# A change to a kernel

A Trainium2 kernel in raw Bass. Each change is traced through the code before it is run; then its result is given, and at the end why.

## The inputs

From the reference program:

~~~python
D_MODEL = 4096
BATCH = 1
SEQ = 256
DEPTH = 1
N_MIXERS = 2
N_ATTN_LAYERS = (DEPTH + N_MIXERS - 1) // N_MIXERS
N_POOL_LAYERS = DEPTH // N_MIXERS
HEAD_DIM = 128
N_HEADS = D_MODEL // HEAD_DIM
N_KV = 8
GROUP = N_HEADS // N_KV
Q_W = N_HEADS * HEAD_DIM
KV_W = N_KV * HEAD_DIM
ATTN_IN_W = 2 * Q_W + 2 * KV_W
WINDOW = 128
BLOCK = 128
ATTN_SCALE = HEAD_DIM ** -0.5
POOL_EXPAND = 2
POOL_W = POOL_EXPAND * D_MODEL
POOL_WINDOWS = (2, 4, 8, 16)
N_POOL_GROUPS = len(POOL_WINDOWS)
POOL_GW = POOL_W // N_POOL_GROUPS
PLE_DIM = 256
EPS = 1e-6
kernel_name = "hybrid_swa_pool_ple_encoder"
_drawn_inputs = setup_inputs
def setup_inputs(seed: int = 0) -> dict:
    key = jax.random.key(seed)
    ks = jax.random.split(key, 16)
    f32 = jnp.float32
    nrm = lambda k, shape, s: jax.random.normal(k, shape, f32) * s
    return {
        "x": nrm(ks[0], (BATCH, SEQ, D_MODEL), 1.0),
        "p": nrm(ks[1], (DEPTH, BATCH, SEQ, PLE_DIM), 1.0),
        "norm_g": 1.0 + nrm(ks[2], (DEPTH, D_MODEL), 0.02),
        "attn_w_in": nrm(ks[3], (N_ATTN_LAYERS, D_MODEL, ATTN_IN_W), D_MODEL ** -0.5),
        "attn_q_norm_g": 1.0 + nrm(ks[4], (N_ATTN_LAYERS, HEAD_DIM), 0.02),
        "attn_k_norm_g": 1.0 + nrm(ks[5], (N_ATTN_LAYERS, HEAD_DIM), 0.02),
        "attn_sink": nrm(ks[6], (N_ATTN_LAYERS, N_HEADS), 0.5),
        "attn_w_out": nrm(ks[7], (N_ATTN_LAYERS, Q_W, D_MODEL), Q_W ** -0.5),
        "pool_w_in": nrm(ks[8], (N_POOL_LAYERS, D_MODEL, 2 * POOL_W), D_MODEL ** -0.5),
        "pool_w_grp": nrm(ks[9], (N_POOL_LAYERS, N_POOL_GROUPS, POOL_GW, POOL_GW), POOL_GW ** -0.5),
        "pool_scale": 1.0 + nrm(ks[10], (N_POOL_LAYERS, POOL_W), 0.1),
        "pool_w_out": nrm(ks[11], (N_POOL_LAYERS, POOL_W, D_MODEL), POOL_W ** -0.5),
        "ple_norm_g": 1.0 + nrm(ks[12], (DEPTH, D_MODEL), 0.02),
        "ple_w_gate": nrm(ks[13], (DEPTH, D_MODEL, D_MODEL), D_MODEL ** -0.5),
        "ple_w_proj": nrm(ks[14], (DEPTH, PLE_DIM, D_MODEL), PLE_DIM ** -0.5),
    }
def setup_inputs(seed=0):
    import zlib
    import numpy as np
    out = dict(_drawn_inputs(seed))
    spreads = {}
    factors = {'norm_g': 8.0,
     'attn_q_norm_g': 8.0,
     'attn_k_norm_g': 8.0,
     'attn_sink': 5.96,
     'ple_norm_g': 64.0,
     'p': 3.717,
     'ple_w_gate': 5.554,
     'ple_w_proj': 3.706}
    for name, (base, spread) in spreads.items():
        noise = np.random.default_rng([zlib.crc32(name.encode()), seed]).standard_normal(out[name].shape)
        drawn = base * np.exp(spread * noise) if base else spread * noise
        out[name] = __import__('jax').numpy.asarray(drawn.astype(out[name].dtype))
    for name, factor in factors.items():
        out[name] = (out[name] * factor).astype(out[name].dtype)
    return out
~~~

## The kernel

This version passes the check below. Parts that the changes do not touch are left out, as marked.

~~~python
import concourse.bass as bass
from concourse import mybir
from contextlib import ExitStack
from dataclasses import dataclass
F32 = mybir.dt.float32
F32R = mybir.dt.float32r
I32 = mybir.dt.int32
ALU = mybir.AluOpType
ACT = mybir.ActivationFunctionType
X_AXIS = mybir.AxisListType.X
P = 128
SEQ = 256
D_MODEL = 4096
TOK = SEQ // P
KT = D_MODEL // P
N = 512
HEAD_DIM = 128
N_KV = 8
GROUP = 4
KV_W = N_KV * HEAD_DIM
Q_W = D_MODEL
PLE = 256
PLE_T = PLE // P
# ... lines 24 to 28 left out
RING = 4
AHEAD = RING
G_Q0 = 4
G_Z = lambda c: 5 + 2 * c
G_OUT = G_Z(N_KV - 1) + 1
NOUT = D_MODEL // N
PAIRS = NOUT // 2
# ... lines 36 to 38 left out
N_EXT = QUADS // 2 - 1
X_CHUNKS, Z_CHUNKS, Y_CHUNKS = (4, 6), (6, 8), (1, 4)
OUT_OPS, GATE_OPS = 12, 8
P1, P6, P5, P7 = 4, 5, 6, 7
# ... lines 43 to 56 stand in the diff
    pair: int
    pos: int
# ... lines 59 to 124 left out
        q.raw = min((0, 2, RING), key=lambda r: raw_free[r + 1])
# ... lines 126 to 131 left out
def encoder_layer(nc, x, xT, pT, norm_gT, w_in, q_gT, k_gT, sink, w_out, ple_gT, w_gate, w_proj, out):
    x = x[0]
    w_in, w_out, w_gate, w_proj, out = w_in[0], w_out[0], w_gate[0], w_proj[0], out[0]
    ctx = ExitStack()
    with ctx:
        def sb(name, shape, dt=F32):
            return ctx.enter_context(nc.sbuf_tensor(name, shape, dt))
        def sem(name):
            return ctx.enter_context(nc.semaphore(name))
        aT_hi = sb("aT_hi", [P, KT, SEQ], F32R)
        aT_lo = sb("aT_lo", [P, KT, SEQ], F32R)
        with ExitStack() as under:
            stage = under.enter_context(nc.sbuf_tensor("stage", [P, KT * SEQ], F32))
        sb("stage_low", [P, 4096])
        wp_hi, wp_lo = (sb(name, [P, PLE_T, N], F32R)[:, :, :] for name in ("wp_hi", "wp_lo"))
        ext_stage = sb("ext_stage", [P, 2, 1024], F32R)
        stage4 = stage[:, :].rearrange("q (c h n) -> q c h n", c=8, h=2)
        nextT = stage[:, :].rearrange("q (j t) -> q j t", t=SEQ)
        nextT4 = stage[:, :].rearrange("q (c a t) -> q c a t", a=4, t=SEQ)
        raw = sb("raw", [P, RING, 2 * N])
        w_hi = sb("w_hi", [P, RING, 2 * N], F32R)
        w_lo = sb("w_lo", [P, RING, 2 * N], F32R)
# ... lines 154 to 156 left out
        PT_hi, PT_lo = sb("PT_hi", [P, TOK, GROUP * P], F32R), sb("PT_lo", [P, TOK, GROUP * P], F32R)
# ... lines 158 to 169 left out
        ext_hi, ext_lo = sb("ext_hi", [P, N_EXT, 3, P], F32R), sb("ext_lo", [P, N_EXT, 3, P], F32R)
        sb("arena_mid", [P, 3328])
        ext_arena = sb("ext_arena", [P, 2, 1024], F32R)
# ... lines 173 to 177 left out
        S = at(5632, 1024).rearrange("q (h s) -> q h s", h=GROUP)
# ... lines 179 to 189 left out
        wp0_raw = [cc[:, b, :].rearrange("q (a n) -> q a n", a=PLE_T) for b in range(2)]
        u = at(9472, 512)
# ... lines 192 to 204 stand in the diff
            return copy_at.get(g, copy_at[G_Q0])
        def tile(t, b):
            return cc[:, t, b * N:(b + 1) * N]
        def pj(t, b):
            return stage4[:, 2 * t + b, 0, :]
        def x1r(m, t, b):
            return T[:, b, :] if (m, t) == (PAIRS - 1, 1) else stage4[:, b, 1, :]
# ... lines 212 to 228 left out
        bank = [ctx.enter_context(nc.psum_tensor(f"bank{i}", [P, N], F32)) for i in range(8)]
        acc = [bank[0:2], bank[2:4]]
        raw_in = [sem(f"raw_in{i}") for i in range(RING)]
# ... lines 232 to 238 stand in the diff
        ident_zero, ident_ready = sem("ident_zero"), sem("ident_ready")
        iota_ready, dist_f, dist_neg = sem("iota_ready"), sem("dist_f"), sem("dist_neg")
# ... lines 241 to 248 left out
        kv_hi, kv_lo = sem("kv_hi"), sem("kv_lo")
# ... lines 250 to 261 left out
        wp_in = [sem(f"wp_in{b}") for b in range(2)]
        wp_top, wp_split, proj_ps, pj_out = sem("wp_top"), sem("wp_split"), sem("proj_ps"), sem("pj_out")
# ... lines 264 to 270 stand in the diff
        raw_in += [sem(f"raw_in{k}") for k in (4, 5)]
        def pair_quads(s, m):
# ... lines 273 to 279 left out
        def _(sp):
            def load(h, i, w, col):
                if not (isinstance(h, int) and h < RING):
                    sp.wait_ge(lo_done, h - (RING - 1))
                src = w[2 * P * i:2 * P * (i + 1), bass.ds(col, N)].rearrange("(a q) n -> q a n", q=P)
                dst = raw[:, i % RING, :].rearrange("q (a n) -> q a n", a=2)
                sp.dma_start(dst, src).then_inc(raw_in[i % RING], 16)
# ... lines 287 to 289 left out
            def load_x(j, n, landed):
                src = xT[P * j:P * (j + n), :].rearrange("(j q) t -> q j t", q=P)
                sp.dma_start(nextT[:, j:j + n, :], src).then_inc(landed, 16)
            def load_keys(j):
                if j >= RING:
                    sp.wait_ge(lo_done, j - (RING - 1))
                sp.dma_start(raw[:, j % RING, :], w_in[P * j:P * (j + 1), Q_W:Q_W + KV_W]).then_inc(raw_in[j % RING], 16)
# ... lines 297 to 302 stand in the diff
            load_keys(2)
            sp.wait_ge(raw_in[1], 16)
            for j in range(3, KT):
                load_keys(j)
                if j in X_AFTER:
                    k = X_AFTER.index(j) + 1
# ... lines 309 to 316 left out
            def load_quad(q):
                w = w_out if q.stage == OUT else w_gate
                if q.pair == 0 and q.raw == RING:
                    sp.wait_ge(conv_lo, QUADS * (q.stage + 1))
                for h in range(2):
                    sp.wait_ge(lo_done, q.raw_free[h])
# ... lines 323 to 326 left out
                    else:
                        col = (2 * q.pair + b) * N
                        src = w[j * P:(j + 2) * P, col:col + N].rearrange("(a q) n -> q a n", q=P)
                        dst = dst.rearrange("q (a n) -> q a n", a=2)
                    sp.dma_start(dst, src).then_inc(raw_in[q.raw + h], 16)
# ... lines 332 to 345 left out
            def load_x1r(m, t):
# ... lines 347 to 352 left out
                else:
                    sp.wait_ge(out_ready, 4 * m + 2 * t)
                src = out[t * P:(t + 1) * P, m * 2 * N:(m + 1) * 2 * N].rearrange("q (b n) -> q b n", b=2)
                dst = T[:, 0:2, :] if (m, t) == (PAIRS - 1, 1) else stage4[:, 0:2, 1, :]
                sp.dma_start(dst, src).then_inc(x1r_in, 16)
            def store(m):
                sp.wait_ge(out_ready, 4 * m + 4)
                sp.dma_start(out[:, m * 2 * N:(m + 1) * 2 * N].rearrange("(t q) n -> q t n", q=P), cc).then_inc(out_stored, 16)
            for k, q in enumerate(loads):
# ... lines 362 to 369 left out
                elif n == 4 and s == GATE and m == 0:
                    sp.wait_ge(spilled, 16 * PAIRS)
                    sp.wait_ge(x1_tp, NOUT)
                    sp.wait_ge(x1_sq, 4 * PAIRS)
# ... lines 374 to 379 left out
                elif n == 13 and s == GATE:
                    load_x1r(m, 0)
                    if m < PAIRS - 1:
                        sp.wait_ge(wp_split, 2 * m + 2)
                        for b in range(2):
# ... lines 385 to 394 stand in the diff
            pool.wait_ge(ident_zero, 1)
# ... lines 396 to 427 left out
        def _(act):
            def hi_half(g, i):
                act.wait_ge(raw_in[i % RING], g * (16 * HALVES // RING) + 16 * (i // RING + 1))
                if not (isinstance(g, int) and g == 0 and i < RING):
                    act.wait_ge(pe_half, g * HALVES + (i - RING + 1))
                nc.scalar.activation(w_hi[:, i % RING, :], raw[:, i % RING, :], ACT.Copy).then_inc(hi_done, 1)
            def hi_seven(g, i, n):
                act.wait_ge(raw_in[i % RING], g * (16 * HALVES // RING) + 16 * (i // RING + 1))
                act.wait_ge(pe_half, g * HALVES + (i - RING + 1))
                nc.scalar.activation(w_hi[:, i % RING, B256:], raw[:, i % RING, B256:], ACT.Copy).then_inc(hi_done, 1)
                act.wait_ge(sum_step, n * 3 + 3)
                nc.scalar.activation(slot_hi[SEVEN_SLOT[i]], T7.rearrange("q k n -> q (k n)"), ACT.Copy)\
                  .then_inc(sum_hi, 1)
            def scaled_x(i):
                act.wait_ge(xT_lo, HALVES)
                for j in (2 * i, 2 * i + 1):
# ... lines 444 to 452 stand in the diff
            def scale_sums(g, n):
# ... lines 454 to 456 left out
                nc.scalar.activation(both[:, 0, B256:], copy7(g)[:, 0:B256], ACT.Copy, scale=r[:, 0:1])
                nc.scalar.activation(both[:, 0, 0:B256], both[:, 0, 0:B256], ACT.Copy, scale=r[:, 0:1])
# ... lines 459 to 465 stand in the diff
                act.wait_ge(x_landed[i // 2], 16)
                for jj in range(2):
                    j = 2 * i + jj
                    last = nc.scalar.activation(aT_hi[:, j, :], nextT[:, j, :], ACT.Copy, scale=g1T[:, j:j + 1])
                last.then_inc(xT_hi, 1)
            def x_squares(m):
# ... lines 472 to 474 left out
                nc.scalar.activation(xT_sq[m % 2], nextT[:, 8 * m:8 * m + 8, :], ACT.Square).then_inc(sq_ready, 1)
# ... lines 476 to 527 left out
            def ext_hi_part(s, chunks, count):
                lo, hi = chunks
# ... lines 530 to 539 left out
            def s1_hi(s):
                q = pair_quads(s, 0)[7]
                act.wait_ge(pe_half, ends(q, 1))
                lo, hi = Y_CHUNKS
# ... lines 544 to 590 left out
            def gate_sigmoids(m):
                for (t, b), op in (((0, 0), 1), ((0, 1), 4), ((1, 0), 7), ((1, 1), 8)):
                    act.wait_ge(evac, evac_base(GATE, m) + op)
                    nc.scalar.activation(tile(t, b), tile(t, b), ACT.Sigmoid, scale=r[:, t:t + 1]).then_inc(gate_ready, 1)
            def wp_hi_part(m, b):
                act.wait_ge(wp_in[b], 16 * m + 16)
                if m == 0:
                    q = pair_quads(OUT, PAIRS - 1)[QUADS - 1]
                    act.wait_ge(pe_half, ends(q, 1))
                    nc.scalar.activation(wp0_hi[b], wp0_raw[b], ACT.Copy).then_inc(wp_top, 1)
                else:
                    act.wait_ge(proj_ps, 2 * m + b)
                    act.wait_ge(conv_lo, 2 * QUADS)
                    nc.scalar.activation(wp_hi, wp_raw[b], ACT.Copy).then_inc(wp_top, 1)
            def pj_copy(m, b):
                act.wait_ge(proj_ps, 2 * m + b + 1)
                act.wait_ge(gated, 4 * m)
# ... lines 608 to 613 left out
            def first_tiles():
                act.wait_ge(x_first, 16)
                nc.scalar.activation(aT_hi[:, 0, :], nextT[:, 0, :], ACT.Copy, scale=g1T[:, 0:1]).then_inc(first_xhi, 1)
                act.wait_ge(w_first, 16)
                nc.scalar.activation(w_hi[:, 0, 0:N], raw[:, 0, 0:N], ACT.Copy).then_inc(first_hi, 1)
                act.wait_ge(raw_in[0], 16)
# ... lines 620 to 626 stand in the diff
                for j in (2 * i, 2 * i + 1):
                    hi_half(j // HALVES, j % HALVES)
# ... lines 629 to 636 left out
            for g in (2, 3, 4):
                for i in range(HALVES):
                    if g >= G_V1 and i in seven_steps(g):
                        hi_seven(g, i, seven_nth(g, i))
                    else:
                        hi_half(g, i)
                    if i == 8 and g <= 3:
                        k_transposed(g - 2)
                    elif i == 7 and g == 4:
# ... lines 646 to 655 stand in the diff
                        copy_products(g, g * HALVES + seven_steps(g)[-1] + 1)
            def attention(c, i):
                if i == 0:
                    scale_sums(G_Q0, c + 1)
# ... lines 660 to 673 left out
                elif i == 2:
                    z_sigmoid(c)
# ... lines 676 to 688 stand in the diff
                    if i == 5:
                        halve_bias(c)
                    elif i == 9:
# ... lines 692 to 697 stand in the diff
                attention(c, i)
                if i >= AHEAD:
                    if i < AHEAD + 8:
                        convert_hi(i - AHEAD, G_Z(c), go_T, (i - AHEAD) // 2 + 1)
# ... lines 702 to 741 left out
            for s in (OUT, GATE):
                for m in range(PAIRS):
                    for q in pair_quads(s, m):
                        pos = q.pos
                        for h in range(q.units):
# ... lines 747 to 795 left out
                            if s == GATE and (pos, h) == (14, 1):
                                if m < PAIRS - 1:
                                    wp_hi_part(m + 1, 0)
# ... lines 799 to 807 stand in the diff
                dve.wait_ge(hi_done, g * HALVES + (i + 1))
                nc.vector.tensor_tensor(w_lo[:, i % RING, :], raw[:, i % RING, :],
                                        w_hi[:, i % RING, :].bitcast(F32), ALU.subtract).then_inc(lo_done, 1)
            def sums_seven(g, i, n):
                dve.wait_ge(raw_in[i % RING], g * (16 * HALVES // RING) + 16 * (i // RING + 1))
                if not (isinstance(n, int) and n == 0):
                    dve.wait_ge(sum_lo, n)
                b = raw[:, i % RING, :].rearrange("q (k n) -> q k n", k=4)
                nc.vector.tensor_tensor(T7[:, 1:3, :], b[:, 1:3, :], b[:, 0:1, :].to_broadcast([P, 2, B256]), ALU.subtract)\
                  .then_inc(sum_step, 1)
                dve.wait_ge(sum_step, n * 3 + 1)
                nc.vector.tensor_tensor(T7[:, 0, :], b[:, 2, :], T7[:, 1, :], ALU.add).then_inc(sum_step, 1)
                dve.wait_ge(sum_step, n * 3 + 2)
                nc.vector.tensor_tensor(T7[:, 3, :], b[:, 3, :], T7[:, 0, :], ALU.subtract).then_inc(sum_step, 1)
            def lo_seven(g, i, n):
                dve.wait_ge(hi_done, g * HALVES + (i + 1))
                nc.vector.tensor_tensor(w_lo[:, i % RING, B256:], raw[:, i % RING, B256:],
                                        w_hi[:, i % RING, B256:].bitcast(F32), ALU.subtract).then_inc(lo_done, 1)
                dve.wait_ge(sum_hi, n + 1)
                nc.vector.tensor_tensor(slot_lo[SEVEN_SLOT[i]], T7.rearrange("q k n -> q (k n)"),
                                        slot_hi[SEVEN_SLOT[i]].bitcast(F32), ALU.subtract).then_inc(sum_lo, 1)
            def comb_x(i, n):
                dve.wait_ge(x_scaled, n + 1)
                a11, a21 = nextT[:, 2 * i, 0:P], nextT[:, 2 * i, P:2 * P]
                a12, a22 = nextT[:, 2 * i + 1, 0:P], nextT[:, 2 * i + 1, P:2 * P]
                nc.vector.scalar_tensor_tensor(a22, a21, -1.0, a22, ALU.mult, ALU.subtract).then_inc(comb_own, 1)
                dve.wait_ge(comb_own, 3 * n + 1)
                nc.vector.tensor_tensor(a21, a11, a21, ALU.subtract).then_inc(comb_own, 1)
                dve.wait_ge(comb_own, 3 * n + 2)
                nc.vector.scalar_tensor_tensor(a11, a22, -1.0, a11, ALU.mult, ALU.subtract).then_inc(comb_own, 1)
                dve.wait_ge(comb_own, 3 * n + 3)
# ... lines 839 to 847 stand in the diff
                dve.wait_ge(sum_lo, sevens)
                nc.vector.tensor_tensor(both[:, 1, 0:B256], bank[7][:, 0:B256], p1, ALU.add).then_inc(p_sums, 1)
                dve.wait_ge(p_sums, n * 4 + 1)
                nc.vector.tensor_tensor(both[:, 1, B256:], bank[7][:, B256:], both[:, 1, 0:B256], ALU.add).then_inc(p_sums, 1)
                nc.vector.tensor_tensor(both[:, 0, 0:B256], both[:, 1, 0:B256], p5, ALU.add).then_inc(p_sums, 1)
                dve.wait_ge(p_sums, n * 4 + 3)
                nc.vector.tensor_tensor(both[:, 1, 0:B256], both[:, 1, B256:], p5, ALU.add).then_inc(p_sums, 1)
            nc.vector.memset(kc_hi[:, :].bitcast(F32), 0.0).then_inc(warm_ready, 1)
# ... lines 856 to 858 left out
            nc.vector.scalar_tensor_tensor(dist, dist, -1.0, dist, ALU.mult, ALU.min).then_inc(dist_neg, 1)
# ... lines 860 to 875 left out
            nc.vector.tensor_tensor(w_lo[:, 0, 0:N], raw[:, 0, 0:N], w_hi[:, 0, 0:N].bitcast(F32), ALU.subtract)\
              .then_inc(first_lo, 1)
            dve.wait_ge(hi_done, 1)
            nc.vector.tensor_tensor(w_lo[:, 0, N:2 * N], raw[:, 0, N:2 * N], w_hi[:, 0, N:2 * N].bitcast(F32),
# ... lines 880 to 886 stand in the diff
                    last = x_low(j)
                last.then_inc(xT_lo, 1)
                for j in (2 * i, 2 * i + 1):
                    lo_half(j // HALVES, j % HALVES)
                if i in SQUARE_STEPS:
                    add_squares(SQUARE_STEPS.index(i))
# ... lines 893 to 910 left out
            def qk_squares(g):
                dve.wait_ge(acc_free, g + 1)
                flat = qk.rearrange("q t n -> q (t n)")
                nc.vector.tensor_tensor(squares, flat, flat, ALU.mult).then_inc(qk_sq, 1)
# ... lines 915 to 930 left out
            nc.vector.tensor_scalar(nsink[:, :], nsink[:, :], -1.0, None, ALU.mult).then_inc(nsink_ready, 1)
            for g in (2, 3, 4):
                e = g - 2
                for i in range(HALVES):
# ... lines 935 to 952 left out
                    elif i == 6 and g <= 3:
                        dve.wait_ge(qk_rstd, e + 1)
                        nc.vector.tensor_tensor(
                            qk.rearrange("q t (h n) -> q (t h) n", n=HEAD_DIM),
                            qk.rearrange("q t (h n) -> q (t h) n", n=HEAD_DIM),
                            rstd[:, :, :].rearrange("q t h -> q (t h)").unsqueeze(2)
# ... lines 959 to 972 stand in the diff
                    last = nc.vector.scalar_tensor_tensor(qT_lo[:, t, :], bank[4 + t][:, :], qgT[:, :],
                                                          qT_hi[:, t, :].bitcast(F32), ALU.mult, ALU.subtract)
# ... lines 975 to 987 left out
            def maxima(c, b):
# ... lines 989 to 995 left out
                nc.vector.tensor_tensor(sd[:, b, :], nm[:, b, :], sinks, ALU.subtract).then_inc(max_ready, 1)
# ... lines 997 to 1035 left out
            def gating(c, i):
# ... lines 1037 to 1044 left out
                elif i == 6:
                    dve.wait_ge(sz_tp, c + 1)
                    dve.wait_ge(o_ready, c * 2 + 2)
                    for jj in range(2):
                        heads = oT.rearrange("q b (h n) -> q h b n", h=GROUP)[:, 2 * jj:2 * jj + 2]
                        last = nc.vector.tensor_tensor(
                            nextT[:, bass.ds(c * 4 + 2 * jj, 2), :].rearrange("q h (b n) -> q h b n", b=TOK),
                            bank[4 + jj][:, :].rearrange("q (h b n) -> q h b n", h=2, b=TOK), heads, ALU.mult)
                    last.then_inc(go_T, 1)
            def convert_lo(k, i):
# ... lines 1055 to 1076 stand in the diff
                attention(c, i)
                if i >= AHEAD:
                    if i < AHEAD + 8:
                        convert_lo(i - AHEAD + 1, i - AHEAD)
            def lo_unit(q, h):
                dve.wait_ge(hi_done, ends(q, h))
                dst, top = slot_lo[q.slots[h]], slot_hi[q.slots[h]].bitcast(F32)
                if q.strassen and h == 0:
                    dst, top, src = dst[:, 0:N], top[:, 0:N], raw_set(q.raw)[:, 0, 0:N]
# ... lines 1086 to 1089 left out
                nc.vector.tensor_tensor(dst, src, top, ALU.subtract).then_inc(lo_done, 1)
            def weight_sums_1(q):
                for h in range(2):
                    dve.wait_ge(raw_in[q.raw + h], q.raw_count)
                dve.wait_ge(lo_done, q.sums_free)
                if q.pair == 0 and q.i == strassen_from(q.stage, 0):
                    dve.wait_ge(ext_done, 3 * q.stage + 3)
                elif q.stage == GATE and q.i == strassen_from(GATE, q.pair):
                    dve.wait_ge(evac, evac_base(GATE, q.pair - 1) + GATE_OPS)
                both = raw_set(q.raw)
                nc.vector.tensor_tensor(T[:, 1:3, :], both[:, :, N:2 * N],
                                        both[:, 0, :].rearrange("q (b n) -> q b n", b=2), ALU.subtract).then_inc(t_done, 1)
            def weight_sums_2(q):
                b21, b22 = raw_set(q.raw)[:, 1, 0:N], raw_set(q.raw)[:, 1, N:2 * N]
                dve.wait_ge(t_done, 3 * q.nth + 1)
                nc.vector.tensor_tensor(T[:, 0, :], b22, T[:, 1, :], ALU.subtract).then_inc(t_done, 1)
                dve.wait_ge(t_done, 3 * q.nth + 2)
                nc.vector.tensor_tensor(T[:, 3, :], b21, T[:, 0, :], ALU.subtract).then_inc(t_done, 1)
            def combos(s, chunks, count):
                lo, hi = chunks
                base = 9 * s + 3 * (count - 1)
                part = combos_of[chunks].rearrange("q (e k t) -> q e k t", k=3, t=P)
# ... lines 1112 to 1124 left out
            def ext_lo_part(s, chunks, count):
                lo, hi = chunks
# ... lines 1127 to 1132 left out
            def s1_lo(s):
                lo, hi = Y_CHUNKS
# ... lines 1135 to 1239 left out
            def gate_products(m):
                dve.wait_ge(pj_out, 2 * m + 2)
                for k, (t, b) in enumerate(TILES):
                    dve.wait_ge(gate_ready, 4 * m + k + 1)
                    nc.vector.tensor_tensor(tile(t, b), pj(t, b), tile(t, b), ALU.mult).then_inc(gated, 1)
            def outputs(m, t):
                dve.wait_ge(x1r_in, 16 * (2 * m + t + 1))
                for b in range(2):
                    dve.wait_ge(gated, 4 * m + 2 * t + b + 1)
                    nc.vector.tensor_tensor(tile(t, b), x1r(m, t, b), tile(t, b), ALU.add).then_inc(out_ready, 1)
            def wp_lo_part(m, b):
                dve.wait_ge(wp_top, 2 * m + b + 1)
                if m == 0:
                    dst, src, top = wp0_lo[b], wp0_raw[b], wp0_hi[b]
                else:
                    dst, src, top = wp_lo, wp_raw[b], wp_hi
                nc.vector.tensor_tensor(dst, src, top.bitcast(F32), ALU.subtract).then_inc(wp_split, 1)
            def row_means():
                dve.wait_ge(x1_sq, 4 * PAIRS)
                nc.vector.tensor_reduce(ssr[:, :], ss1[:, :, :], X_AXIS, ALU.add).then_inc(ss_sum, 1)
# ... lines 1260 to 1266 stand in the diff
                x11, x12, x21, x22 = tile(0, 0), tile(0, 1), tile(1, 0), tile(1, 1)
                dve.wait_ge(p1_out, PAIRS + 1)
# ... lines 1269 to 1271 left out
                add_bank(x12, P5, x22, ALU.add)
                add_bank(x21, P7, x22, ALU.add)
# ... lines 1274 to 1296 stand in the diff
                    for q in qs:
                        pos = q.pos
# ... lines 1299 to 1342 left out
            last_sum_of(0)
            last_sum_of(1)
            last_product(0)
            last_output(0)
            last_product(1)
# ... lines 1348 to 1357 stand in the diff
                for jj in range(2):
                    whi = w_hi[:, i % RING, jj * N:(jj + 1) * N]
                    wlo = w_lo[:, i % RING, jj * N:(jj + 1) * N]
                    for t in range(TOK):
                        ahi, alo = hi_of(jj, t), lo_of(jj, t)
                        nc.tensor.matmul(outs[t][:, :], ahi, wlo, start=first and jj == 0, stop=False)
                        nc.tensor.matmul(outs[t][:, :], ahi, whi, start=False, stop=False)
                        last = nc.tensor.matmul(outs[t][:, :], alo, whi, start=False, stop=final and jj == 1)
                last.then_inc(pe_half, 1)
            def a_tile(j, t):
                return aT_hi[:, j, t * P:(t + 1) * P], aT_lo[:, j, t * P:(t + 1) * P]
            def half(g, i, pair):
# ... lines 1370 to 1376 stand in the diff
                shi, slo = slot_hi[SEVEN_SLOT[i]], slot_lo[SEVEN_SLOT[i]]
# ... lines 1378 to 1387 stand in the diff
                    if products7 is summed:
                        pe.wait_ge(sum_lo, n + 1)
                    for ps, (ahi, alo), hi, lo, k, begins, closes in products7:
                        cols = slice(k * B256, (k + 1) * B256)
                        nc.tensor.matmul(ps, ahi, lo[:, cols], start=begins, stop=False)
                        nc.tensor.matmul(ps, ahi, hi[:, cols], start=False, stop=False)
                        last = nc.tensor.matmul(ps, alo, hi[:, cols], start=False, stop=closes)
                last.then_inc(pe_half, 1)
# ... lines 1396 to 1406 left out
                last.then_inc(done, 1)
# ... lines 1408 to 1418 stand in the diff
                        nc.tensor.matmul(ps, ahi, wlo[:, cols], start=j == 0, stop=False)
                        nc.tensor.matmul(ps, ahi, whi[:, cols], start=False, stop=False)
                        last = nc.tensor.matmul(ps, alo, whi[:, cols], start=False, stop=j == KT - 1)
                last.then_inc(pe_half, 1)
            pe.wait_ge(warm_ready, 1)
# ... lines 1424 to 1434 left out
            for g in (2, 3, 4):
# ... lines 1436 to 1439 left out
                for i in range(HALVES):
                    if g >= G_V1 and i in seven_steps(g):
# ... lines 1442 to 1448 stand in the diff
                    else:
# ... lines 1450 to 1455 left out
            def scores(c, b):
                if b == 0:
                    pe.wait_ge(kv_lo, c + 1)
# ... lines 1459 to 1485 left out
            def attention(c, i):
                if i == 1:
                    pe.wait_ge(acc_free, c * 2 + G_Z(0))
# ... lines 1489 to 1501 left out
            def gating(c, i):
                if i == 3:
# ... lines 1504 to 1510 stand in the diff
                    half(g, i, 1)
                    attention(c, i)
# ... lines 1513 to 1522 stand in the diff
                half(G_Z(c), i, 1)
                attention(c, i)
            def ext_tile(i, k):
                e = (i - 3) // 2
                return ext_hi[:, e, k, :], ext_lo[:, e, k, :]
            def bank_ready(s, m, k):
                if (s, m) == (OUT, 0):
# ... lines 1530 to 1533 left out
                    else:
                        pe.wait_ge(go_T, N_KV)
# ... lines 1536 to 1555 left out
            def dense_unit(q, h, touched, total):
                pe.wait_ge(lo_done, ends(q, h))
                whi, wlo = slot_hi[q.slots[h]], slot_lo[q.slots[h]]
# ... lines 1559 to 1570 left out
            def tile_quad(q, touched, total):
                pe.wait_ge(lo_done, ends(q, 1))
                for t in range(TOK):
                    for h in range(2):
                        whi, wlo = slot_hi[q.slots[h]], slot_lo[q.slots[h]]
# ... lines 1576 to 1579 left out
            def strassen_unit(q, h, touched, total):
# ... lines 1581 to 1589 left out
                whi, wlo = slot_hi[q.slots[h]], slot_lo[q.slots[h]]
# ... lines 1591 to 1601 left out
            def projection(m, b):
                pe.wait_ge(wp_split, 2 * m + b + 1)
                if m == 0:
                    pe.wait_ge(x1_T, NOUT)
                    pe.wait_ge(pT_split, 1)
                    whi, wlo = wp0_hi[b], wp0_lo[b]
                else:
                    pe.wait_ge(evac, evac_base(GATE, m - 1) + GATE_OPS)
                    whi, wlo = wp_hi, wp_lo
# ... lines 1611 to 1680 left out
~~~

## The check

Each version is built for the chip and then run in the instruction-level simulator with its race detector on. The run must end, and the outputs must be finite and agree with the reference within bounds. A version can fail by a data race, a semaphore race, a deadlock, NaN or inf, wrong values, a read of memory that it has not written, or a refusal by the build. The simulator fills memory that was never written with NaN and refuses most reads of bytes that still belong to an earlier tile.

## Change 1, to the kernel above

~~~diff
--- before.py
+++ after.py
@@ -43,14 +43,18 @@
 LAST_FAST = QUADS - 3
 SQUARE_STEPS = (6, 8, 9, 11, 12, 14, 15)
 WARM = 20
+LAST_PARTS = ((0, 0, 0, N), (1, 0, 0, N), (0, 1, 0, N), (1, 1, 0, N // 2), (1, 1, N // 2, N))
 X_AFTER = (3, 4, 6, 10, 14, 18, 22)
-G_V1, SEVEN = 3, {3: (5, 8, 11), 4: (2, 5, 8, 11)}
+G_V1, SEVEN = 3, {3: (6, 8, 10, 11), 4: (2, 4, 6, 8, 10, 11)}
+COMBINED = (2, 8, 10, 11, 6, 4)
+MOVE_C = N_KV // 2
+NQ7 = len(SEVEN[4])
 B256 = 256
-SEVEN_SLOT = {2: 4, 5: 5, 8: 4, 11: 5}
+SEVEN_SLOT = {2: 4, 4: 5, 6: 4, 8: 5, 10: 4, 11: 5}
 def seven_steps(g):
     return SEVEN.get(g, SEVEN[G_Q0])
 def seven_nth(g, i):
-    return seven_steps(g).index(i) + (0 if g == G_V1 else 3)
+    return seven_steps(g).index(i) + (0 if g == G_V1 else len(SEVEN[G_V1]))
 @dataclass
 class Quad:
     stage: int
@@ -192,13 +196,17 @@
         u_gate = T[:, 0, :]
         wp_raw = [stage4[:, 2:4, 1, :], at(9472, 1024).rearrange("q (a n) -> q a n", a=PLE_T)]
         p_in = u.rearrange("q (j t) -> q j t", j=PLE_T)
-        ext_at = {2: ext_stage[:, 0, :], 5: ext_stage[:, 1, :], 8: ext_arena[:, 0, :], 11: ext_arena[:, 1, :]}
+        ext_at = {2: ext_stage[:, 0, :], 8: ext_stage[:, 1, :], 10: ext_arena[:, 0, :], 11: ext_arena[:, 1, :],
+                  6: wp_hi.rearrange("q a n -> q (a n)"), 4: wp_lo.rearrange("q a n -> q (a n)")}
+        ext_at = {i: (e[:, 0:4 * P], e[:, 4 * P:8 * P]) for i, e in ext_at.items()}
+        hi_flat, lo_flat = (e[:, :, :, :].rearrange("q e k t -> q (e k t)") for e in (ext_hi, ext_lo))
+        moved_at = {6: (hi_flat[:, 0:512], hi_flat[:, 512:1024]), 4: (hi_flat[:, 2048:2560], lo_flat[:, 384:896])}
         T7 = at(5632, 1024).rearrange("q (k n) -> q k n", k=4)
         sums_at = {G_V1: stage[:, 0:1024], G_Q0: at(5632, 1024)}
         copy_at = {G_V1: stage[:, 3072:3584], G_Q0: at(7680, 512)}
-        def ext7(i, k):
-            e = ext_at[i]
-            return e[:, k * P:(k + 1) * P], e[:, 4 * P + k * P:4 * P + (k + 1) * P]
+        def ext7(i, k, moved):
+            top, low = moved_at[i] if moved and i in moved_at else ext_at[i]
+            return top[:, k * P:(k + 1) * P], low[:, k * P:(k + 1) * P]
         def sums7(g):
             return sums_at.get(g, sums_at[G_Q0]).rearrange("q (t n) -> q t n", t=TOK)
         def copy7(g):
@@ -232,7 +240,8 @@
         hi_done, lo_done = sem("hi_done"), sem("lo_done")
         pe_half = sem("pe_half")
         acc_free = sem("acc_free")
-        x_first, x_second, w_first, warm_ready = sem("x_first"), sem("x_second"), sem("w_first"), sem("warm_ready")
+        x_first, x_second, w_first, w_second = sem("x_first"), sem("x_second"), sem("w_first"), sem("w_second")
+        warm_ready, second_hi, second_lo = sem("warm_ready"), sem("second_hi"), sem("second_lo")
         first_hi, first_lo, first_xhi, first_xlo = sem("first_hi"), sem("first_lo"), sem("first_xhi"), sem("first_xlo")
         x_landed = [sem(f"x_landed{i}") for i in range(KT // 4)]
         g1_landed, vec_landed, sink_landed = sem("g1_landed"), sem("vec_landed"), sem("sink_landed")
@@ -264,7 +273,7 @@
         x1r_in, gate_ready, gated, out_ready = sem("x1r_in"), sem("gate_ready"), sem("gated"), sem("out_ready")
         out_stored, last_sum = sem("out_stored"), sem("last_sum")
         x_scaled, x_comb, comb_own = sem("x_scaled"), sem("x_comb"), sem("comb_own")
-        comb_hi, comb_lo = sem("comb_hi"), sem("comb_lo")
+        comb_hi, comb_lo, ext_moved = sem("comb_hi"), sem("comb_lo"), sem("ext_moved")
         sum_step, sum_hi, sum_lo = sem("sum_step"), sem("sum_hi"), sem("sum_lo")
         p_copied, p_sums, p_scaled = sem("p_copied"), sem("p_sums"), sem("p_scaled")
         table, loads = plan()
@@ -297,6 +306,8 @@
             load_x(0, 1, x_first)
             sp.dma_start(raw[:, 0, 0:N], w_in[0:P, Q_W:Q_W + N]).then_inc(w_first, 16)
             load_x(1, 1, x_second)
+            sp.dma_start(raw[:, 1, 0:N], w_in[P:2 * P, Q_W:Q_W + N]).then_inc(w_second, 16)
+            sp.dma_start(raw[:, 1, N:2 * N], w_in[P:2 * P, Q_W + N:Q_W + 2 * N]).then_inc(raw_in[1], 16)
             sp.wait_ge(w_first, 16)
             load_x(2, 2, x_landed[0])
             sp.wait_ge(raw_in[0], 16)
@@ -385,10 +396,11 @@
                             load_wp(m + 1, b, wp_raw[b])
             m = PAIRS - 1
             load_x1r(m, 1)
-            for k, (t, b) in enumerate(((0, 0), (1, 0), (0, 1), (1, 1))):
+            for k, (t, b, lo, hi) in enumerate(LAST_PARTS):
                 sp.wait_ge(out_ready, 4 * m + k + 1)
-                sp.dma_start(out[t * P:(t + 1) * P, (2 * m + b) * N:(2 * m + b + 1) * N], tile(t, b)).then_inc(out_stored, 16)
-            sp.wait_ge(out_stored, 16 * (PAIRS - 1) + 64)
+                col = (2 * m + b) * N
+                sp.dma_start(out[t * P:(t + 1) * P, col + lo:col + hi], tile(t, b)[:, lo:hi]).then_inc(out_stored, 16)
+            sp.wait_ge(out_stored, 16 * (PAIRS - 1) + 80)
         @block.gpsimd
         def _(pool):
             pool.memset(ident[:, :], 0.0).then_inc(ident_zero, 1)
@@ -444,9 +456,20 @@
                     last = nc.scalar.activation(nextT[:, j, :], nextT[:, j, :], ACT.Copy, scale=g1T[:, j:j + 1])
                 last.then_inc(x_scaled, 1)
             def comb_high(i):
-                act.wait_ge(x_comb, (2, 5, 8, 11).index(i) + 1)
-                nc.scalar.activation(ext_at[i][:, 0:4 * P],
+                act.wait_ge(x_comb, COMBINED.index(i) + 1)
+                if i == 6:
+                    act.wait_ge(comb_lo, COMBINED.index(8) + 1)
+                elif i == 4:
+                    act.wait_ge(comb_lo, COMBINED.index(11) + 1)
+                nc.scalar.activation(ext_at[i][0],
                                      nextT[:, 2 * i:2 * i + 2, :].rearrange("q j t -> q (j t)"), ACT.Copy).then_inc(comb_hi, 1)
+            def move_combinations():
+                act.wait_ge(comb_lo, len(COMBINED))
+                act.wait_ge(kv_lo, MOVE_C)
+                for i in (6, 4):
+                    for part in range(2):
+                        last = nc.scalar.activation(moved_at[i][part], ext_at[i][part].bitcast(F32), ACT.Copy)
+                last.then_inc(ext_moved, 1)
             def copy_products(g, end):
                 act.wait_ge(pe_half, end)
                 nc.scalar.activation(copy7(g), bank[6][:, :], ACT.Copy).then_inc(p_copied, 1)
@@ -459,7 +482,6 @@
                 nc.scalar.activation(both[:, 1, :], both[:, 1, :], ACT.Copy, scale=r[:, 1:2]).then_inc(p_scaled, 1)
             act.dma_start(g1T[:, :], norm_gT).then_inc(g1_landed, 16)
             act.dma_start(raw[:, 0, N:2 * N], w_in[0:P, Q_W + N:Q_W + 2 * N]).then_inc(raw_in[0], 16)
-            act.dma_start(raw[:, 1, :], w_in[P:2 * P, Q_W:Q_W + KV_W]).then_inc(raw_in[1], 16)
             act.wait_ge(consts_ready, 1)
             nc.scalar.activation(sd[:, 0, 0:1], ones[:, :], ACT.Copy).then_inc(table_loaded, 1)
             def xT_hi_pair(i):
@@ -620,7 +642,10 @@
                 nc.scalar.activation(w_hi[:, 0, N:2 * N], raw[:, 0, N:2 * N], ACT.Copy).then_inc(hi_done, 1)
                 act.wait_ge(x_second, 16)
                 nc.scalar.activation(aT_hi[:, 1, :], nextT[:, 1, :], ACT.Copy, scale=g1T[:, 1:2]).then_inc(xT_hi, 1)
-                hi_half(0, 1)
+                act.wait_ge(w_second, 16)
+                nc.scalar.activation(w_hi[:, 1, 0:N], raw[:, 1, 0:N], ACT.Copy).then_inc(second_hi, 1)
+                act.wait_ge(raw_in[1], 16)
+                nc.scalar.activation(w_hi[:, 1, N:2 * N], raw[:, 1, N:2 * N], ACT.Copy).then_inc(hi_done, 1)
             first_tiles()
             for i in range(1, HALVES):
                 xT_hi_pair(i)
@@ -646,10 +671,10 @@
                         act.wait_ge(qk_T, 2)
                         act.wait_ge(acc_free, 4)
                         split_kv(0)
-                    if g == 2 and i in (3, 4, 5, 6):
-                        scaled_x((2, 5, 8, 11)[i - 3])
-                    elif g == 2 and i in (10, 11, 12, 13):
-                        comb_high((2, 5, 8, 11)[i - 10])
+                    if g == 2 and 2 <= i < 8:
+                        scaled_x(COMBINED[i - 2])
+                    elif g == 2 and 9 <= i < 15:
+                        comb_high(COMBINED[i - 9])
                     elif g == 4 and i == 0:
                         scale_sums(G_V1, 0)
                     if g >= G_V1 and i == HALVES - 1:
@@ -676,13 +701,13 @@
             def halve_bias(c):
                 act.wait_ge(scores_sb, c * 2 + 2)
                 nc.scalar.activation(bias, bias, ACT.Copy, scale=0.5).then_inc(bias_ready, 1)
-            with act.Fori(0, N_KV - 1) as c:
+            def head_group(c):
                 for i in range(HALVES):
                     hi_half(c * 2 + G_Z(0), i)
                     attention(c, i)
                 for i in range(HALVES):
                     if i in seven_steps(G_Z(0) + 1):
-                        hi_seven(c * 2 + (G_Z(0) + 1), i, c * 4 + (4 + seven_nth(G_Z(0) + 1, i)))
+                        hi_seven(c * 2 + (G_Z(0) + 1), i, c * NQ7 + (NQ7 + seven_nth(G_Z(0) + 1, i)))
                     else:
                         hi_half(c * 2 + (G_Z(0) + 1), i)
                     gating(c, i)
@@ -692,6 +717,11 @@
                         split_kv(c + 1)
                 act.wait_ge(go_T, c + 1)
                 copy_products(G_Q0, (c * 2 + (G_Z(0) + 1)) * HALVES + seven_steps(G_Q0)[-1] + 1)
+            with act.Fori(0, MOVE_C) as c:
+                head_group(c)
+            move_combinations()
+            with act.Fori(MOVE_C, N_KV - 1) as c:
+                head_group(c)
             c = N_KV - 1
             for i in range(HALVES):
                 hi_half(G_Z(c), i)
@@ -799,9 +829,10 @@
                                 else:
                                     copy_last_p1()
             m = PAIRS - 1
-            for k, (t, b) in enumerate(((0, 0), (1, 0), (0, 1), (1, 1))):
+            for k, (t, b, lo, hi) in enumerate(LAST_PARTS):
                 act.wait_ge(last_sum, k + 1)
-                nc.scalar.activation(tile(t, b), tile(t, b), ACT.Sigmoid, scale=r[:, t:t + 1]).then_inc(gate_ready, 1)
+                part = tile(t, b)[:, lo:hi]
+                nc.scalar.activation(part, part, ACT.Sigmoid, scale=r[:, t:t + 1]).then_inc(gate_ready, 1)
         @block.vector
         def _(dve):
             def lo_half(g, i):
@@ -839,9 +870,8 @@
                 nc.vector.tensor_tensor(a12, a12, a11, ALU.subtract).then_inc(x_comb, 1)
             def comb_low(i, n):
                 dve.wait_ge(comb_hi, n + 1)
-                nc.vector.tensor_tensor(ext_at[i][:, 4 * P:],
-                                        nextT[:, 2 * i:2 * i + 2, :].rearrange("q j t -> q (j t)"),
-                                        ext_at[i][:, 0:4 * P].bitcast(F32), ALU.subtract).then_inc(comb_lo, 1)
+                nc.vector.tensor_tensor(ext_at[i][1], nextT[:, 2 * i:2 * i + 2, :].rearrange("q j t -> q (j t)"),
+                                        ext_at[i][0].bitcast(F32), ALU.subtract).then_inc(comb_lo, 1)
             def add_products(g, n, sevens):
                 both, p1, p5 = sums7(g), copy7(g)[:, 0:B256], copy7(g)[:, B256:]
                 dve.wait_ge(p_copied, n + 1)
@@ -880,7 +910,12 @@
                                     ALU.subtract).then_inc(lo_done, 1)
             dve.wait_ge(xT_hi, 1)
             x_low(1).then_inc(xT_lo, 1)
-            lo_half(0, 1)
+            dve.wait_ge(second_hi, 1)
+            nc.vector.tensor_tensor(w_lo[:, 1, 0:N], raw[:, 1, 0:N], w_hi[:, 1, 0:N].bitcast(F32), ALU.subtract)\
+              .then_inc(second_lo, 1)
+            dve.wait_ge(hi_done, 2)
+            nc.vector.tensor_tensor(w_lo[:, 1, N:2 * N], raw[:, 1, N:2 * N], w_hi[:, 1, N:2 * N].bitcast(F32),
+                                    ALU.subtract).then_inc(lo_done, 1)
             for i in range(1, HALVES):
                 dve.wait_ge(xT_hi, i + 1)
                 for j in (2 * i, 2 * i + 1):
@@ -959,14 +994,14 @@
                                 .to_broadcast([P, TOK * GROUP, HEAD_DIM]), ALU.mult).then_inc(k_normed, 1)
                     elif i == 8 and g == 4:
                         split_kv(0)
-                    if g == 2 and i in (7, 8, 9, 10):
-                        comb_x((2, 5, 8, 11)[i - 7], i - 7)
-                    elif g == 2 and i in (11, 12, 13, 14):
-                        comb_low((2, 5, 8, 11)[i - 11], i - 11)
+                    if g == 2 and 7 <= i < 13:
+                        comb_x(COMBINED[i - 7], i - 7)
+                    if g == 2 and 10 <= i < 16:
+                        comb_low(COMBINED[i - 10], i - 10)
                     if g >= G_V1 and i + 1 in seven_steps(g):
                         sums_seven(g, i + 1, seven_nth(g, i + 1))
                     elif g >= G_V1 and i == HALVES - 1:
-                        add_products(g, g - G_V1, 3 if g == G_V1 else 7)
+                        add_products(g, g - G_V1, len(SEVEN[G_V1]) + (g - G_V1) * NQ7)
             def q_lo(c):
                 dve.wait_ge(qk_T, c + 3)
                 for t in range(TOK):
@@ -1055,22 +1090,28 @@
                 dve.wait_ge(conv_hi, k)
                 nc.vector.tensor_tensor(aT_lo[:, 2 * i:2 * i + 2, :], nextT[:, 2 * i:2 * i + 2, :],
                                         aT_hi[:, 2 * i:2 * i + 2, :].bitcast(F32), ALU.subtract).then_inc(conv_lo, 1)
-            with dve.Fori(0, N_KV - 1) as c:
+            def head_group(c, moved):
                 for i in range(HALVES):
                     lo_half(c * 2 + G_Z(0), i)
                     attention(c, i)
                 g = G_Z(0) + 1
                 for i in range(HALVES):
                     if i in seven_steps(g):
-                        lo_seven(c * 2 + g, i, c * 4 + (4 + seven_nth(g, i)))
+                        lo_seven(c * 2 + g, i, c * NQ7 + (NQ7 + seven_nth(g, i)))
                     else:
                         lo_half(c * 2 + g, i)
+                    if moved and i == 6:
+                        dve.wait_ge(ext_moved, 1)
                     gating(c, i)
                     if i == 10:
                         split_kv(c + 1)
                     if i + 1 in seven_steps(g):
-                        sums_seven(c * 2 + g, i + 1, c * 4 + (4 + seven_nth(g, i + 1)))
-                add_products(G_Q0, c + 2, c * 4 + 11)
+                        sums_seven(c * 2 + g, i + 1, c * NQ7 + (NQ7 + seven_nth(g, i + 1)))
+                add_products(G_Q0, c + 2, c * NQ7 + (len(SEVEN[G_V1]) + 2 * NQ7))
+            with dve.Fori(0, MOVE_C) as c:
+                head_group(c, False)
+            with dve.Fori(MOVE_C, N_KV - 1) as c:
+                head_group(c, True)
             c = N_KV - 1
             for i in range(HALVES):
                 lo_half(G_Z(c), i)
@@ -1260,7 +1301,6 @@
                 dve.wait_ge(ss_sum, 1)
                 nc.vector.tensor_scalar(ssr[:, :], ssr[:, :], 1.0 / D_MODEL, EPS, ALU.mult, ALU.add)\
                   .then_inc(mean_ready, 1)
-            LAST = ((0, 0), (1, 0), (0, 1), (1, 1))
             def last_products_added():
                 m = PAIRS - 1
                 e = evac_base(GATE, m)
@@ -1274,23 +1314,26 @@
                 dve.wait_ge(evac, e + 3)
                 add_bank(x22, P5, x21, ALU.add)
             def last_sum_of(k):
-                t, b = LAST[k]
+                t, b, lo, hi = LAST_PARTS[k]
                 if k == 0:
                     dve.wait_ge(evac, evac_base(GATE, PAIRS - 1) + 4)
                 dve.wait_ge(pe_half, ends(pair_quads(GATE, PAIRS - 1)[QUADS - 2 + b], t))
-                nc.vector.tensor_tensor(tile(t, b), bank[t + 2 * b][:, :], tile(t, b), ALU.add).then_inc(last_sum, 1)
+                part = tile(t, b)[:, lo:hi]
+                nc.vector.tensor_tensor(part, bank[t + 2 * b][:, lo:hi], part, ALU.add).then_inc(last_sum, 1)
             def last_product(k):
-                t, b = LAST[k]
+                t, b, lo, hi = LAST_PARTS[k]
                 if k == 0:
                     dve.wait_ge(pj_out, 2 * PAIRS)
                 dve.wait_ge(gate_ready, 4 * (PAIRS - 1) + k + 1)
-                nc.vector.tensor_tensor(tile(t, b), pj(t, b), tile(t, b), ALU.mult).then_inc(gated, 1)
+                part = tile(t, b)[:, lo:hi]
+                nc.vector.tensor_tensor(part, pj(t, b)[:, lo:hi], part, ALU.mult).then_inc(gated, 1)
             def last_output(k):
-                t, b = LAST[k]
+                t, b, lo, hi = LAST_PARTS[k]
                 if k == 0:
                     dve.wait_ge(x1r_in, 32 * PAIRS)
                 dve.wait_ge(gated, 4 * (PAIRS - 1) + k + 1)
-                nc.vector.tensor_tensor(tile(t, b), x1r(PAIRS - 1, t, b), tile(t, b), ALU.add).then_inc(out_ready, 1)
+                part = tile(t, b)[:, lo:hi]
+                nc.vector.tensor_tensor(part, x1r(PAIRS - 1, t, b)[:, lo:hi], part, ALU.add).then_inc(out_ready, 1)
             for s in (OUT, GATE):
                 for m in range(PAIRS):
                     qs = pair_quads(s, m)
@@ -1348,10 +1391,13 @@
             last_sum_of(2)
             last_output(1)
             last_product(2)
+            last_output(2)
             last_sum_of(3)
-            last_output(2)
+            last_sum_of(4)
             last_product(3)
             last_output(3)
+            last_product(4)
+            last_output(4)
         @block.tensor
         def _(pe):
             def products(outs, hi_of, lo_of, i, first, final):
@@ -1370,7 +1416,7 @@
                 pe.wait_ge(lo_done, g * HALVES + (i + 1))
                 products(acc[pair], lambda jj, t: aT_hi[:, 2 * i + jj, t * P:(t + 1) * P],
                          lambda jj, t: aT_lo[:, 2 * i + jj, t * P:(t + 1) * P], i, i == 0, i == HALVES - 1)
-            def half_seven(g, i, pair, n):
+            def half_seven(g, i, pair, n, moved=False):
                 steps = seven_steps(g if isinstance(g, int) else G_Q0)
                 first, final = i == steps[0], i == steps[-1]
                 whi, wlo = w_hi[:, i % RING, B256:], w_lo[:, i % RING, B256:]
@@ -1378,10 +1424,10 @@
                 left, right = slice(0, B256), slice(B256, 2 * B256)
                 own = ((bank[6][:, left], a_tile(2 * i, 0), whi, wlo, 0, first, False),
                        (acc[pair][0][:, right], a_tile(2 * i + 1, 0), whi, wlo, 2, False, False),
-                       (acc[pair][0][:, left], ext7(i, 2), whi, wlo, 1, False, False))
-                summed = ((bank[7][:, left], ext7(i, 0), shi, slo, 0, first, False),
-                          (bank[6][:, right], ext7(i, 3), shi, slo, 1, False, final),
-                          (bank[7][:, right], ext7(i, 1), shi, slo, 2, False, final),
+                       (acc[pair][0][:, left], ext7(i, 2, moved), whi, wlo, 1, False, False))
+                summed = ((bank[7][:, left], ext7(i, 0, moved), shi, slo, 0, first, False),
+                          (bank[6][:, right], ext7(i, 3, moved), shi, slo, 1, False, final),
+                          (bank[7][:, right], ext7(i, 1, moved), shi, slo, 2, False, final),
                           (acc[pair][1][:, right], a_tile(2 * i + 1, 1), shi, slo, 3, False, False))
                 pe.wait_ge(lo_done, g * HALVES + (i + 1))
                 for products7 in (own, summed):
@@ -1408,11 +1454,13 @@
             def keys(j):
                 whi, wlo = w_hi[:, j % RING, :], w_lo[:, j % RING, :]
                 pe.wait_ge(first_xlo if j == 0 else xT_lo, j // 2 + 1)
-                if j:
+                if j > 1:
                     pe.wait_ge(lo_done, j + 1)
                 for b in range(2):
-                    if j == 0:
-                        pe.wait_ge(lo_done if b else first_lo, 1)
+                    if j <= 1 and b == 1:
+                        pe.wait_ge(lo_done, j + 1)
+                    elif j <= 1:
+                        pe.wait_ge(second_lo if j else first_lo, 1)
                     for t in range(TOK):
                         ahi, alo = aT_hi[:, j, t * P:(t + 1) * P], aT_lo[:, j, t * P:(t + 1) * P]
                         ps, cols = bank[4 + 2 * b + t][:, :], slice(b * N, (b + 1) * N)
@@ -1442,7 +1490,7 @@
                         if i == seven_steps(g)[0]:
                             if g == G_V1:
                                 pe.wait_ge(acc_free, 2)
-                                pe.wait_ge(comb_lo, 4)
+                                pe.wait_ge(comb_lo, len(COMBINED))
                             else:
                                 pe.wait_ge(p_scaled, 1)
                         half_seven(g, i, g % 2, seven_nth(g, i))
@@ -1504,7 +1552,7 @@
                     pe.wait_ge(acc_free, c * 2 + (G_Z(0) + 1))
                     pe.wait_ge(o_ready, c * 2 + 2)
                     transpose_columns(sg, bank[4:6], sz_tp)
-            with pe.Fori(0, N_KV - 1) as c:
+            def head_group(c, moved):
                 g = c * 2 + G_Z(0)
                 pe.wait_ge(acc_free, g - 1)
                 for i in range(HALVES):
@@ -1513,10 +1561,16 @@
                 pe.wait_ge(acc_free, g)
                 for i in range(HALVES):
                     if i in seven_steps(G_Q0):
-                        half_seven(g + 1, i, 0, c * 4 + (4 + seven_nth(G_Z(0) + 1, i)))
+                        if moved and i == seven_steps(G_Q0)[0]:
+                            pe.wait_ge(ext_moved, 1)
+                        half_seven(g + 1, i, 0, c * NQ7 + (NQ7 + seven_nth(G_Z(0) + 1, i)), moved)
                     else:
                         half(g + 1, i, 0)
                     gating(c, i)
+            with pe.Fori(0, MOVE_C) as c:
+                head_group(c, False)
+            with pe.Fori(MOVE_C, N_KV - 1) as c:
+                head_group(c, True)
             c = N_KV - 1
             pe.wait_ge(acc_free, G_Z(c) - 1)
             for i in range(HALVES):
~~~

### Trace

1. The hunks in order.
 - Constants: `LAST_PARTS` has five parts. `SEVEN` grows to `(6, 8, 10, 11)` and `(2, 4, 6, 8, 10, 11)`. `SEVEN_SLOT` becomes `{2: 4, 4: 5, 6: 4, 8: 5, 10: 4, 11: 5}`. `COMBINED`, `MOVE_C = 4` and `NQ7 = 6` are new.
 - `ext_at` also uses `wp_hi` and `wp_lo`; `moved_at` lies in `ext_hi` and `ext_lo`.
 - New semaphores are `w_second`, `second_hi`, `second_lo` and `ext_moved`.
 - SP: the loads of key tile 1 move here in two parts; the last stores become five.
 - ACT: `comb_high` waits, `move_combinations`, the second tile in halves, a new combination schedule, a split head loop and five sigmoids.
 - DVE: `comb_low`, the second tile in halves, a new schedule, `head_group(c, moved)` and the tail parts.
 - PE: `half_seven(..., moved)`, `keys` for j = 1, and a split head loop with an `ext_moved` wait.

2. `seven_nth` and the counts. At g = 3, n is 0..3. At g = 4, n is 4..9, and in loop trip c it is 6c + 10..15, from `c * NQ7 + (NQ7 + seven_nth(...))` with seven_nth 4..9. `add_products` waits for `len(SEVEN[G_V1]) + (g - G_V1) * NQ7`: 4 at g = 3 and 10 at g = 4. In the loop it waits for 6c + 16. All three equal the last n plus one, so the counts agree.

3. Slots 4 and 5: can a step refill a sum slot that PE still reads? The writer is `hi_seven`. It runs `act.wait_ge(pe_half, g * HALVES + (i - RING + 1))`, converts `w_hi`, runs `act.wait_ge(sum_step, n * 3 + 3)`, then writes `slot_hi[SEVEN_SLOT[i]]`. The wait for step i proves that steps 0..i-4 have finished.
 - Step 6 refills slot 4, read at step 2. It waits for 16g + 3, so steps 0..2 are done. Closed.
 - Step 8 refills slot 5, read at step 4. It waits for 16g + 5, so steps 0..4 are done. Closed.
 - Step 10 refills slot 4, read at step 6. It waits for 16g + 7, so steps 0..6 are done. Closed.
 - Step 11 refills slot 5, read at step 8. It waits for 16g + 8, so only steps 0..7 are done. Step 8 is not covered.
 The old map refilled a slot six steps later: 2 to 8 and 5 to 11. The new distance of 3 is less than RING = 4.

4. Does another edge order PE's step 8 before this write? `sum_step` comes from `sums_seven(g, 11, n)` on DVE, which waits for `raw_in` and for `sum_lo` n, step 10's low part. That follows `lo_seven` of step 10, which waits for `hi_done` and `sum_hi`. Step 10 on ACT asked PE only for 16g + 7. The raw load waits for `lo_done`, a DVE count. None of these carries completion of PE step 8. PE step 8 reads `slot_hi[5]` and `slot_lo[5]` in `summed`, and only its closing `last.then_inc(pe_half, 1)` raises 16g + 9, which step 11 does not await.

5. Could neighbouring work supply the edge? At g = 3, `k_transposed` after step 8 waits on a transpose whose PE position is left out, so that pass might be covered. At g = 4 the printed ACT branches are at i == 7 (`qk_T, 2`, `acc_free, 4`) and i == 0. DVE has `split_kv(0)` at 8. In the loops, DVE `gating` at i == 6 waits for `sz_tp`, and `split_kv(c + 1)` comes at 10 on DVE. Some bodies are left out; no printed line awaits PE's step 8.

6. Real numbers at g = 4. ACT reaches step 11 when `pe_half` is 72, which is when PE begins step 8 (completion gives 73). The `w_hi` conversion targets ring slot 3, read by step 7, and is safe. Then `sum_step` n = 9 needs 30, which DVE can deliver without PE. The write to `slot_hi[5]` is then free to run while PE has its 21 matmuls of step 8 in flight, of which the last 12 use `shi` and `slo`. DVE's `slot_lo[5]` write in `lo_seven` follows with only `hi_done` and `sum_hi`. This is an unordered write against reads in SBUF.

7. The combinations. Counting from `stage`, `stage_low` takes floats 0..4095, `wp_hi` 4096..5119 (tiles j 16..19), `wp_lo` 5120..6143 (j 20..23) and `ext_stage` the rest. Does filling `wp_hi` at i = 6 destroy the source for 8 (j 16, 17)? `act.wait_ge(comb_lo, COMBINED.index(8) + 1)` requires 2, after 8's low part. For i = 4 the wait is 4, after 10 and 11. DVE does those at steps 11..13; ACT asks at 13 and 14. No cycle appears, and the overlap is ordered.

8. The schedule. `scaled_x` index k is at ACT 2 + k, `comb_x` at DVE 7 + k, `comb_high` at ACT 9 + k and `comb_low` at DVE 10 + k. Each waits for an earlier stage, so it closes. `pe.wait_ge(comb_lo, len(COMBINED))` asks for 6, which is reached.

9. The move. Gating of c = 4 writes nextT j 16..19 over `wp_hi`; `dve.wait_ge(ext_moved, 1)` at i == 6 precedes it. PE also waits before its first moved step. The loops cover 0..3 and 4..6. The aliases of the destination `ext_hi` are in left-out lines and are not judged.

10. Key tile 1. `w_second` guards columns 0..N and `raw_in[1]` gets a single 16 for the rest. `keys(1)` waits for `second_lo` and then `lo_done` 2. Each half is written before it is read.

11. The tail. The five parts raise `last_sum`, `gate_ready`, `gated` and `out_ready` in DVE or ACT order. The stores give 16 * 5 = 80, matching `16 * (PAIRS - 1) + 80`. Part 4 shares bank 3 with part 3, and only DVE reads it after the products. Closed.

12. Weighing. The fault of steps 3 to 6 is the only one found: at step 11 of a seven-product group, ACT and then DVE overwrite slot 5 while PE may still read it for step 8. It is met at g = 4 at the latest and again in every head trip. Wrong sums could follow, but the unordered accesses should be reported first. The forecast is a data race.

Verdict before the run: it fails with a data race (chance of passing: 9 in 100).

### Result

The version failed with a data race.

~~~text
RaceCondition: Single-core race (core 0)
WRITE(PT_hi) without proper synchronization with prior op READ(PT_hi) which is PE instruction #737, but this WRITE is only synchronized with PE instructions through #725.
Prior Instruction I-7403 :  PE Matmult out=[dt.float32@bank7_set:[[512, 128], [1, 256]]] in=[dt.float32r@PT_hi_set:[[1024, 128], [1, 256]], dt.float32r@ext_stage_set+1536:[[2048, 128], [1, 128]]] start_tensor_calc=False stop_tensor_calc=False tile_size=(128, 128) tile_position=(0, 0) 
Current Instruction I-1525 : ACT Activation wait:S[sum_step]>=12 out=[dt.float32r@PT_hi_set:[[1024, 128], [1, 1024]]] in=[dt.float32@arena_set+5632:[[10752, 128], [1, 1024]], 0, 1, 0] func=ActivationFunctionType.Copy  update:S[sum_hi]++1
~~~

## Trying a fix

Step 3 of the trace found this: `S[sum_step]>=12` is n = 3, step 11 at g = 3, refilling slot 5 (`PT_hi`). The prior read at `ext_stage_set+1536` is `ext_at[8]`, low part, k = 0: step 8. PE #725 is too early to cover #737.

~~~diff
--- before.py
+++ after.py
@@ -448,4 +448,6 @@
                 act.wait_ge(pe_half, g * HALVES + (i - RING + 1))
                 nc.scalar.activation(w_hi[:, i % RING, B256:], raw[:, i % RING, B256:], ACT.Copy).then_inc(hi_done, 1)
+                if i == 11:
+                    act.wait_ge(pe_half, g * HALVES + (8 + 1))
                 act.wait_ge(sum_step, n * 3 + 3)
                 nc.scalar.activation(slot_hi[SEVEN_SLOT[i]], T7.rearrange("q k n -> q (k n)"), ACT.Copy)\
~~~

The added wait asks for 16g + 9, raised by the last matmul of step 8, so both reads of slot 5 end before ACT refills it. DVE's low part follows through `sum_hi`. ACT already asks for this count at step 12, and no printed input of PE step 8 needs ACT step 11, so a deadlock looks unlikely. The other refills are at least RING steps apart. The left-out aliases under `moved_at` remain the main risk, along with a second hidden race. Chance of passing: 82 in 100.

The patched version passed the check.

The pass confirms that waiting for the end of PE step 8 removes the race, and that the other hunks hold in the simulator; the patched version was not run on a chip. It cures the fault: the wait adds the missing edge and keeps all six combined steps. It gives up the overlap of step 11's sum conversion with PE step 8. The `pe_half` wait that stands before the `w_hi` conversion could ask for that count instead at step 11; that form was not run.

## Why change 1 failed

The code gives the rule: a wait that reaches back RING steps by itself protects a slot only if it is refilled at least RING steps later; a nearer refill needs another edge. Before the change each slot was refilled at least six steps later, so `hi_seven`'s ring wait covered the sums too. The Trainium skill's architecture overview calls unsynced access by parallel engines a real hazard. A chip could therefore read step 11's sums in step 8; not run.

The trace in hindsight. The forecast was right, for the right cause. Step 3 decided it: "so only steps 0..7 are done". Step 4 excluded the `sum_step`, `sum_lo` and raw-load edges. Step 5 left group 3 open because the PE position of the transpose that `k_transposed` waits on is left out ("that pass might be covered"); the failing run met the race there. Its list of printed ACT branches at g = 4 omits `copy_products` at i == HALVES - 1, which comes after step 11 and so changes nothing. Step 6's figures for g = 4, 72 and 30, recount correctly, as do its 21 matmuls with 12 in `summed`. Step 9 left the aliases of `ext_hi` unjudged; the failing run did not settle them, and the patched version passed with `moved_at` as it was. No second fault showed.

To carry over. When steps that share a buffer slot are moved closer together, compare each refill distance with the number of steps that the reused completion wait reaches back, here RING, and check every pair mapped to one slot. Where the distance is smaller, look for another edge from the last read to the refill, and add one if there is none.
